# Hybrid layer: gated linear attention, state-space mixer, product-key experts

A Trainium2 kernel in Tile, and a series of changes to it. Each change is traced through the code, then its result is given.

The kernel takes 512 tokens as four tiles of 128. `mixers` normalises and transposes them, multiplies by streamed weights as F32R hi/lo pairs in three matmuls (`mm3`), and runs a gated linear attention (`gla_*`) beside a state-space branch (`dts`, `conv`, `ssd_*`). `experts` selects experts by product keys. For the first three tiles (`TD` = 384) it walks 128 expert blocks in four chunks of 32: `u_part` fills a `ring` of 36 slots, `gunit` scales them by gate weights spread with one-hot matmuls, and `hprep` splits them for the output matmuls; the last tile's rows are gathered by GpSimd DMAs. Each tag owns a fixed number of slots, and Tile derives the semaphores from the recorded reads and writes.

## The inputs

The reference program's inputs, by name, type and shape:

~~~text
x: float32 [1, 512, 1024]
norm_mix_w: float32 [1, 1024]
w_in: float32 [1, 1024, 2840]
gla_w_gate2: float32 [1, 16, 256]
gla_b_gate: float32 [1, 256]
gla_norm_w: float32 [1, 128]
ssd_conv_w: float32 [1, 4, 768]
ssd_conv_b: float32 [1, 768]
ssd_dt_bias: float32 [1, 8]
ssd_a_log: float32 [1, 8]
ssd_d: float32 [1, 8]
ssd_norm_w: float32 [1, 512]
w_out: float32 [1, 1024, 1024]
norm_ffn_w: float32 [1, 1024]
peer_w_query: float32 [1, 1024, 2048]
peer_sub_keys: float32 [1, 8, 2, 128, 128]
peer_u: float32 [1, 16384, 1024]
peer_v: float32 [1, 16384, 1024]
norm_final_w: float32 [1024]
~~~

## The kernel

This version passes the check below. Parts that the changes do not touch are left out, as marked.

~~~python
from contextlib import ExitStack
import concourse.bass as bass
import concourse.tile as tile
from concourse import mybir
from concourse._compat import with_exitstack
F32 = mybir.dt.float32
F32R = mybir.dt.float32r
F16 = mybir.dt.float16
BF = mybir.dt.bfloat16
F8 = mybir.dt.float8e4
I32 = mybir.dt.int32
U32 = mybir.dt.uint32
AF = mybir.ActivationFunctionType
OP = mybir.AluOpType
AX = mybir.AxisListType
D = 1024
L = 512
NT = L // 128
EPS = 1e-6
NEG = -1e30
RING = 36
GT = NT - 1
TD = GT * 128
NPU = 3
UQ = (4, 9, 14)
def bc(ap, axis, n):
    shape = list(ap.shape)
    shape.insert(axis, n)
    ix = tuple([slice(None)] * axis + [None])
    return ap[ix].to_broadcast(shape)
class Stream:
    def __init__(s, y, c, nm, src, nraw):
        s.y, s.c, s.nm, s.src, s.nraw, s.raw, s.parts = y, c, nm, src, nraw, {}, {}
        s.nl = s.ns = 0
        s.first = s.pair()
    def pair(s):
        return [s.c.tile([128, 512], F32R, name=s.nm + x, bufs=3) for x in "hl"]
    def loads(s, upto):
        while s.nl <= min(upto, len(s.src) - 1):
            s.raw[s.nl] = s.c.tile([128, 1024], F32, name=s.nm + "r", bufs=s.nraw)
            s.y.load(s.raw[s.nl], s.src[s.nl])
            s.nl += 1
    def split(s, upto, pool=False):
        while s.ns <= min(upto, 2 * len(s.src) - 1):
            i, k = divmod(s.ns, 2)
            hi, lo = s.pair() if s.ns else s.first
            s.y.split(hi, lo, s.raw[i][:, k * 512:(k + 1) * 512], pool)
            s.parts[s.ns] = hi, lo
            if k:
                s.raw.pop(i)
            s.ns += 1
class Layer:
    def __init__(self, ctx, tc, a, out, probe=None):
        self.tc, self.nc, self.a, self.out = tc, tc.nc, a, out
        dr = ctx.enter_context(tc.tile_pool(name="dr", bufs=1, space=bass.MemoryType.DRAM))
        self.hd = [dr.tile([128, D], F32, name=f"hd{t}") for t in range(NT)]
        self.n2d = dr.tile([128, D], F32, name="n2d")
        self.V, self.S, self.T, self.G = tc.nc.vector, tc.nc.scalar, tc.nc.tensor, tc.nc.gpsimd
        self.probe = probe or (lambda n, t: None)
        self.keep = ctx.enter_context(tc.tile_pool(name="keep", bufs=1))
        self.cst = ctx.enter_context(tc.tile_pool(name="cst", bufs=1))
        self.ps = ctx.enter_context(tc.tile_pool(name="ps", bufs=1, space=bass.MemoryType.PSUM))
    def load(self, out, in_):
        return self.nc.sync.dma_start(out, in_)
    def act(self, out, in_, f, **k):
        return self.S.activation(out, in_, f, **k)
    def table(self, name):
        self.S.preload_act_table_set(name)
    def tt(self, out, x, y, op):
        return self.V.tensor_tensor(out, x, y, op=op)
    def stt(self, out, x, s, y, op0, op1, **k):
        return self.V.scalar_tensor_tensor(out, x, s, y, op0=op0, op1=op1, **k)
    def split(self, hi, lo, src, pool=False):
        self.act(hi, src, AF.Copy)
        (self.G if pool else self.V).tensor_tensor(lo, src, hi.bitcast(F32), op=OP.subtract)
    def mm3(self, out, lhi, llo, rhi, rlo, start, stop):
        T = self.T
        T.matmul(out, lhi, rhi, start=start, stop=False)
        T.matmul(out, lhi, rlo, start=False, stop=False)
        T.matmul(out, llo, rhi, start=False, stop=stop)
    def consts(self):
        c, a, V = self.cst, self.a, self.V
        self.ident = c.tile([128, 128], F32, name="ident")
        self.eps = c.tile([128, 1], F32, name="eps")
        V.memset(self.eps, EPS)
        self.mhalf = c.tile([128, 1], F32, name="mhalf")
        V.memset(self.mhalf, -0.5)
    def rstd_tok(self, pool, junk, h, name, dve=False):
        v = pool.tile([128, 4], F32, name=name, bufs=4)
        if dve:
            self.stt(junk, h, 1.0, h, OP.mult, OP.mult, accum_out=v[:, 0:1])
        else:
            self.act(junk, h, AF.Square, accum_out=v[:, 0:1])
        self.V.tensor_scalar(v[:, 1:2], v[:, 0:1], 1.0 / D, EPS, op0=OP.mult, op1=OP.add)
        self.G.tensor_tensor(v[:, 2:3], v[:, 1:2], self.mhalf, op=OP.pow)
        return v[:, 2:3]
    def mixers(self):
# ... lines 98 to 100 left out
        c = ctx.enter_context(tc.tile_pool(name="mx", bufs=1))
        cr_ctx = ExitStack()
        cr = cr_ctx.enter_context(tc.tile_pool(name="mxr", bufs=1, side="right"))
        ident = self.ident
        def pt(shape=(128, 512)):
            return ps.tile(list(shape), F32, name="pm", tag="pm", bufs=8)
        def b4(dt=F32, shape=(128, 1024)):
            return c.tile(list(shape), dt, name="b4", tag="b4", bufs=29)
        def tp(shape=(128, L)):
            return cr.tile(list(shape), F32, name="tp", tag="tp", bufs=11)
        def nt():
            return self.keep.tile([128, 8, L], F32R, name="nT", tag="nT", bufs=2)
# ... lines 113 to 115 left out
        def ahead(i, nl=None, ns=None):
            nl, ns = look if nl is None else (nl, ns)
            while seen[0] <= min(i + nl, len(blocks) - 1):
                j = seen[0]
                raws[j] = cr.tile([128, 1024], F32, name="wraw", tag="wraw", bufs=3)
# ... lines 121 to 127 left out
        def wblock(i):
            if 9 < i and look[1] < 7:
                look[:] = look[0] + 1, look[1] + 1
            ahead(i)
            return parts.pop(i)
# ... lines 133 to 139 left out
        wmix = c.tile([128, 8], F32, name="wmix")
        load(wmix, a["w_norm_mix"])
        m64 = tp()
        raws[0] = cr.tile([128, 1024], F32, name="wraw", tag="wraw", bufs=3)
# ... lines 144 to 146 left out
        def cload(name, shape, dt=F32):
            t = c.tile(list(shape), dt, name=name)
            load(t, a[name])
            return t
        wg2 = c.tile([48, 256], F32, name="wg2")
# ... lines 152 to 167 left out
        R = tp()
        V.memset(R, 0.0)
        on128 = c.tile([128, 128], F32, name="on128")
        V.memset(on128, 1.0 / 128)
        on256 = c.tile([128, 128], F32, name="on256")
        V.memset(on256, 1.0 / 256)
        q = c.tile([128, 4, 128], F32, name="att")
        V.memset(q, 0.0)
        ATT = [q, q]
        self.table("natural_log_exp_and_others")
        def square(t):
            v = c.tile([128, 4], F32, name="rs1", bufs=4)
            if t == 2:
                stt(b4(), xs[t], 1.0, xs[t], OP.mult, OP.mult, accum_out=v[:, 0:1])
            else:
                act(b4(), xs[t], AF.Square, accum_out=v[:, 0:1])
            return v
        def power(v):
            V.tensor_scalar(v[:, 1:2], v[:, 0:1], 1.0 / D, EPS, op0=OP.mult, op1=OP.add)
            self.G.tensor_tensor(v[:, 2:3], v[:, 1:2], self.mhalf, op=OP.pow)
        def scale(t, half, on_act):
            x, r = xs[t][:, half * 512:half * 512 + 512], vs_[t][:, 2:3]
            if on_act:
                act(x, x, AF.Copy, scale=r)
            else:
                V.tensor_scalar(x, x, r, None, op0=OP.mult)
        vs_ = [None] * 4
        vs_[0] = square(0)
        power(vs_[0])
        vs_[1] = square(1)
        scale(0, 0, True)
        scale(0, 1, False)
        power(vs_[1])
        vs_[2] = square(2)
        power(vs_[2])
        scale(1, 0, True)
        scale(1, 1, False)
        vs_[3] = square(3)
        scale(2, 0, False)
        power(vs_[3])
        scale(2, 1, False)
        scale(3, 0, True)
        scale(3, 1, False)
        nTh, nTl = nt(), nt()
        nh, nl = [nTh[:, dc, :] for dc in range(8)], [nTl[:, dc, :] for dc in range(8)]
        px = [pt() for _ in range(8)]
        for t in range(NT):
            for dc in range(8):
                T.transpose(px[dc][:, t * 128:(t + 1) * 128], xs[t][:, dc * 128:(dc + 1) * 128], ident)
        for dc in range(8):
            if dc == 0:
# ... lines 219 to 221 left out
            if dc == 4:
                ahead(0, 3, 1)
        negm = c.tile([128, 128], BF, name="negm")
        identb = c.tile([128, 128], BF, name="identb")
        V.tensor_copy(negm, negm0)
        V.tensor_copy(identb, ident)
        selE = c.tile([8, 4, 128], F32, name="selE")
        for j in range(4):
            V.tensor_copy(selE[:, j, :].rearrange("p (g n) -> p g n", g=2), bc(ident[0:8, j:j + 5:4], 2, 64))
        cmask = c.tile([128, 128], U32, name="cmask")
        V.tensor_copy(cmask, cm0)
        nblk = [0]
        def proj():
            hi, lo = wblock(nblk[0])
            nblk[0] += 1
            p = pt()
            for dc in range(8):
                s = slice(dc * 128, dc * 128 + 128)
                self.mm3(p, hi[:, s], lo[:, s], nh[dc], nl[dc], dc == 0, dc == 7)
            return p
# ... lines 242 to 244 left out
        EG, ENG = [], []
        eg_ = b4(F32, (128, 2, L))
        eng_ = b4(F32, (128, 2, L))
        def gate(b):
            p = pt()
            T.matmul(p, wg2[32:48, b * 128:(b + 1) * 128], g0[32:48, :], start=True, stop=True)
            mn, ab = tp(), tp()
            V.tensor_scalar(mn, p, bg[:, b:b + 1], 0.0, op0=OP.add, op1=OP.min)
            act(ab, p, AF.Abs, bias=bg[:, b:b + 1])
            act(ab, ab, AF.Exp, scale=-1.0)
            act(ab, ab, AF.Ln, bias=1.0)
            tt(mn, mn, ab, OP.subtract)
            cs = tp()
            V.tensor_tensor_scan(cs, m64, mn, 0.0, OP.mult, OP.add)
            e, en = eg_[:, b, :], eng_[:, b, :]
            act(e, cs, AF.Exp, scale=1.0 / 16)
            act(en, cs, AF.Exp, scale=-1.0 / 16)
            EG.append(e)
            ENG.append(en)
        ac, ea = c.tile([8, L], F32, name="acum"), c.tile([8, L], F32, name="ea")
        def dts():
            w8 = lambda: tp((8, L))
            zab, u, ln, e1 = w8(), w8(), w8(), w8()
            act(zab, g0[0:8, :], AF.Abs, bias=dtb)
            act(e1, zab, AF.Exp, scale=-1.0)
            V.tensor_scalar(u, e1, 1.0, None, op0=OP.add)
            act(ln, u, AF.Ln)
            inv = w8()
            act(inv, ln, AF.Exp, scale=-1.0)
            t1 = w8()
            stt(t1, u, 1.0, e1, OP.subtract, OP.subtract)
            tt(t1, t1, inv, OP.mult)
            tt(ln, ln, t1, OP.subtract)
            V.tensor_scalar(zab, g0[0:8, :], dtb, 0.0, op0=OP.add, op1=OP.max)
            dt8 = R[0:8, :]
            tt(dt8, zab, ln, OP.add)
            aneg = c.tile([8, 1], F32, name="aneg")
            act(aneg, alog, AF.Exp)
            V.tensor_scalar(u, dt8, aneg, -1.0, op0=OP.mult, op1=OP.mult)
            V.tensor_tensor_scan(ac, m128, u, 0.0, OP.mult, OP.add)
            V.tensor_scalar(R[32:40, :], ac, -1.0, None, op0=OP.mult)
            ac3 = ac.rearrange("p (a b) -> p a b", b=128)
            tt(e1.rearrange("p (a b) -> p a b", b=128), ac3[:, :, 127:128].to_broadcast([8, NT, 128]), ac3, OP.subtract)
            act(e1, e1, AF.Exp)
            act(ea, ac, AF.Exp)
            tt(R[64:72, :], e1, dt8, OP.mult)
        RT = c.tile([128, NT, 128], F32, name="RT")
        dtT = lambda t: RT[:, t, 0:8]
        nacT = lambda t: RT[:, t, 32:40]
        dwT = lambda t: RT[:, t, 64:72]
        def dts2():
            p = pt()
            for t in range(NT):
                T.transpose(p[:, t * 128:(t + 1) * 128], R[:, t * 128:(t + 1) * 128], ident)
            act(RT, p.rearrange("p (t n) -> p t n", t=NT), AF.Copy)
        kin_, kend_, qin_ = b4(F32, (128, 2, L)), b4(F32, (128, 2, L)), b4(F32, (128, 2, L))
        KI, KE, QI = [[t[:, 0, :], t[:, 1, :]] for t in (kin_, kend_, qin_)]
        dec = c.tile([128, 2, 8], F32, name="gdec")
        def kout(b, p):
            tt(KI[b], p, ENG[b], OP.mult)
            eg3 = EG[b].rearrange("p (a b) -> p a b", b=64)
            tt(KE[b].rearrange("p (a b) -> p a b", b=64), KI[b].rearrange("p (a b) -> p a b", b=64),
               eg3[:, :, 63:64].to_broadcast([128, 8, 64]), OP.mult)
            V.tensor_copy(dec[:, b, :], eg3[:, :, 63])
        pk0 = proj()
# ... lines 310 to 322 left out
        for i in range(4):
            hi, lo = wblock(nblk[0])
            nblk[0] += 1
            for t in range(NT):
                s = slice(t * 128, (t + 1) * 128)
                for k in range(2):
                    dc = 2 * i + k
                    f = slice(k * 512, k * 512 + 512)
                    self.mm3(pv[t], nh[dc][:, s], nl[dc][:, s], hi[:, f], lo[:, f], dc == 0, dc == 7)
        dts2()
        vt_ = [b4(F32, (128, 2, 512)) for _ in range(2)]
        vtok = [vt_[t // 2][:, t % 2, :] for t in range(NT)]
        for t in range(NT):
            act(vtok[t], pv[t], AF.Copy)
        SP, ket_, po_, pm_ = {0: None}, {}, {}, {}
        def gla_a(t):
            ts = slice(t * 128, (t + 1) * 128)
            p = pt()
            for b in range(2):
                T.transpose(p[:, b * 128:(b + 1) * 128], KE[b][:, ts], ident)
            ket = c.tile([128, 2, 128], F32, name="ket", bufs=2)
            act(ket, p[:, :256].rearrange("p (b n) -> p b n", b=2), AF.Copy)
            ket_[t] = ket
            pa = [pt(), pt()]
            for h in range(4):
                b, par = h // 2, h % 2
                r = slice(par * 64, par * 64 + 64)
                T.matmul(pa[par][:, b * 128:(b + 1) * 128], KI[b][r, ts], QI[b][r, ts], start=True, stop=True)
            at = ATT[t % 2]
            cmb = bc(cmask, 1, 2)
            for par in range(2):
                V.copy_predicated(at.rearrange("p (b e) n -> p b e n", e=2)[:, :, par, :], cmb,
                                  pa[par][:, :256].rearrange("p (b n) -> p b n", b=2))
        def gla_b(t):
            ket, at = ket_.pop(t), ATT[t % 2]
            for cc in range(2):
                ch = 2 * t + cc
                if ch == 7:
                    break
                r = slice(cc * 64, cc * 64 + 64)
                st = pt()
                for h in range(4):
                    b, par = h // 2, h % 2
                    T.matmul(st[par * 64:par * 64 + 64, b * 128:(b + 1) * 128], ket[r, b, par * 64:par * 64 + 64],
                             vtok[t][r, h * 128:(h + 1) * 128], start=True, stop=True)
                Sn, S = c.tile([128, 2, 128], F32, name="Sg", bufs=4), SP[ch]
                if S is None:
                    act(Sn, st[:, :256].rearrange("p (b n) -> p b n", b=2), AF.Copy)
                else:
                    for b in range(2):
                        stt(Sn[:, b, :], S[:, b, :], dec[:, b, ch:ch + 1], st[:, b * 128:(b + 1) * 128],
                            OP.mult, OP.add)
                SP[ch + 1] = Sn
# ... lines 376 to 392 left out
        SG, SZ, XB = [], [], {}
# ... lines 394 to 409 left out
        def gla_m(t):
            pm = pt()
            T.matmul(pm, on128, sq_.pop(t), start=True, stop=True)
            act(gme[t], pm, AF.Identity, bias=self.eps)
        def rsq(me, tmp):
            r0, r2 = tmp
            act(r0, me, AF.Ln)
            act(r0, r0, AF.Exp, scale=-0.5)
            act(r2, r0, AF.Square)
            stt(r2, r2, -0.5, me, OP.mult, OP.mult)
            stt(me, r2, 1.5, r0, OP.add, OP.mult)
        MG = {}
        def gla_d(i):
            rsq(gme_[i], (b4(F32, (128, 2, 512)), b4(F32, (128, 2, 512))))
            og = mgf[i]
            tt(og, og, gme_[i], OP.mult)
            hi, lo = b4(F32R, (128, 2, 4, 128)), b4(F32R, (128, 2, 4, 128))
            self.split(hi, lo, og.rearrange("p t (k n) -> p t k n", k=4))
            for t in range(2):
                MG[2 * i + t] = hi[:, t], lo[:, t]
# ... lines 430 to 433 left out
        def gout(b):
            p = proj()
            SG.append(sg_[b // 2][:, b % 2, :])
            act(SG[b], p, AF.Silu)
        def zout(b):
            p = proj()
            SZ.append(sz_[b // 2][:, b % 2, :])
            act(SZ[b], p, AF.Silu)
        late = []
        def flush():
            while late:
                act(*late.pop(0), AF.Silu)
        def conv(b):
            p = proj()
            acc = tp()
            act(acc, p, AF.Identity, scale=cw[:, b, 3:4], bias=cb[:, b:b + 1])
            for k in (2, 1, 0):
                sh = 3 - k
                stt(acc[:, sh:], p[:, :L - sh], cw[:, b, k:k + 1], acc[:, sh:], OP.mult, OP.add)
            flush()
            XB[b] = xb_[b // 2][:, b % 2, :]
            late.append((XB[b], acc))
        LM, CE, DEC, XT, Sd, yy = {}, {}, {}, {}, {0: None}, {}
        def ssd_a(t):
            ts = slice(t * 128, (t + 1) * 128)
            px = pt()
            for b in range(4):
                T.transpose(px[:, b * 128:(b + 1) * 128], XB[b][:, ts], ident)
            lm = b4(F32, (128, 8, 128))
            for g in range(2):
                p = pt()
                for j in range(4):
                    h = 4 * g + j
                    T.matmul(p[:, j * 128:(j + 1) * 128], ident[0:8, h:h + 1].to_broadcast([8, 128]), ac[:, ts],
                             start=j == 0, stop=False, skip_group_check=True)
                T.matmul(p, identb, bc(negm, 1, 4), start=False, stop=True, skip_group_check=True)
                for j in range(4):
                    h = 4 * g + j
                    act(lm[:, h, :], p[:, j * 128:(j + 1) * 128], AF.Exp, bias=nacT(t)[:, h:h + 1])
            LM[t] = lm
            p = pt()
            for j in range(4):
                T.matmul(p[:, j * 128:(j + 1) * 128], selE[:, j, :], ea[:, ts], start=True, stop=True)
            ce = tp((128, 4, 128))
            p3 = p.rearrange("p (j l) -> p j l", j=4)
            tt(ce, p3, bc(XB[5][:, ts], 1, 4), OP.mult)
            de = c.tile([128, 4], F32, name="de", bufs=2)
            V.tensor_copy(de, p3[:, :, 127])
            CE[t], DEC[t] = ce, de
            px3 = px.rearrange("p (h n) -> p h n", h=8)
            xdt, xdw = tp((128, 8, 64)), None
            tt(xdt, px3, bc(dtT(t), 2, 64), OP.mult)
            if t < NT - 1:
                xdw = tp((128, 8, 64))
                tt(xdw, px3, bc(dwT(t), 2, 64), OP.mult)
            pb = None
            if t < NT - 1:
                pb = pt()
                T.transpose(pb[:, :128], XB[4][:, ts], ident)
                bt = c.tile([128, 128], F32, name="bt", bufs=2)
                act(bt, pb[:, :128], AF.Copy)
                pb = bt
            psc = [pt(), pt()]
            for g in range(2):
                r = slice(g * 64, g * 64 + 64)
                T.matmul(psc[g][:, :128], XB[4][r, ts], XB[5][r, ts], start=True, stop=True)
                tt(lm[:, 4 * g:4 * g + 4, :], lm[:, 4 * g:4 * g + 4, :], bc(psc[g][:, :128], 1, 4), OP.mult)
            XT[t] = xdt, xdw, pb
        def ssd_b(t):
            ts = slice(t * 128, (t + 1) * 128)
            xdt, xdw, bt = XT.pop(t)
            lm, ce, S = LM.pop(t), CE.pop(t), Sd[t]
            py = [pt(), pt()]
            for h in range(8):
                g, j = h // 4, h % 4
                r = slice(g * 64, g * 64 + 64)
                o = py[g][(j % 2) * 64:(j % 2) * 64 + 64, (j // 2) * 128:(j // 2) * 128 + 128]
                T.matmul(o, xdt[:, h, :], lm[:, h, :], start=True, stop=S is None)
                if S is not None:
                    T.matmul(o, S[r, j, :], ce[r, j, :], start=False, stop=True)
            if t < NT - 1:
                pst = pt()
                for g in range(2):
                    T.matmul(pst[g * 64:g * 64 + 64, :256], bt[:, g * 64:g * 64 + 64], xdw[:, 4 * g:4 * g + 4, :],
                             start=True, stop=True)
                pst3 = pst[:, :256].rearrange("p (j n) -> p j n", j=4)
                Sn = c.tile([128, 4, 64], F32, name="Sd", bufs=2)
                if S is None:
                    act(Sn, pst3, AF.Copy)
                else:
                    tt(Sn, S, bc(DEC[t], 2, 64), OP.mult)
                    tt(Sn, Sn, pst3, OP.add)
                Sd[t + 1] = Sn
            y = tp((128, 4, 128))
            for b in range(4):
                stt(y[:, b, :], XB[b][:, ts], dsk[:, b:b + 1], py[b // 2][:, (b % 2) * 128:(b % 2) * 128 + 128],
                    OP.mult, OP.add)
            for b in range(2):
                tt(y[:, 2 * b:2 * b + 2, :], y[:, 2 * b:2 * b + 2, :], sz_[b][:, :, ts], OP.mult)
            ysq = tp((128, 4, 128))
            act(ysq, y, AF.Square)
            yy[t] = y, ysq
        MS = {}
        def ssd_c(t):
            y, ysq = yy.pop(t)
            pn = pt()
            for g in range(2):
                for b in range(2):
                    T.matmul(pn[:, g * 128:g * 128 + 128], on256, ysq[:, 2 * g + b, :], start=b == 0, stop=b == 1)
            me, r0, r2 = tp((128, 256)), tp((128, 256)), tp((128, 256))
            act(me, pn[:, :256], AF.Identity, bias=self.eps)
            rsq(me, (r0, r2))
            for b in range(4):
                stt(y[:, b, :], y[:, b, :], snw[:, b:b + 1], me[:, (b // 2) * 128:(b // 2) * 128 + 128],
                    OP.mult, OP.mult)
            m = b4(F32R, (128, 2, 4, 128))
            self.split(m[:, 0], m[:, 1], y)
            MS[t] = m
        WO, PO = [], {}
        def op(t, half, cols=(0, 1)):
            if half == 0:
                PO[t] = [pt(), pt()]
            mh, ml = MG[t] if half == 0 else (MS[t][:, 0], MS[t][:, 1])
            for n in cols:
                ns = slice(n * 512, n * 512 + 512)
                for b in range(4):
                    hi, lo = WO[4 * half + b]
                    self.mm3(PO[t][n], mh[:, b, :], ml[:, b, :], hi[:, ns], lo[:, ns],
                             half == 0 and b == 0, half == 1 and b == 3)
        n2_ = {}
        wffn = b4()
        load(wffn, a["w_norm_ffn"].to_broadcast([128, D]))
        h_, rs_ = {}, {}
        def xload(t):
            h_[t] = b4()
            load(h_[t], a["x"][t])
        def hout_a(t):
            p, h = PO.pop(t), h_[t]
            for n in range(2):
                ns = slice(n * 512, n * 512 + 512)
                tt(h[:, ns], p[n], h[:, ns], OP.add)
            rs_[t] = self.rstd_tok(c, b4(), h, "rs2")
        def hout_b(t):
            h = h_.pop(t)
            load(self.hd[t], h)
            n2 = b4()
            stt(n2, h, rs_.pop(t), wffn, OP.mult, OP.mult)
            if t == GT:
                load(self.n2d, n2)
# ... lines 583 to 588 left out
        def hout(t):
            hout_a(t)
            hout_b(t)
# ... lines 592 to 603 left out
        def wo(n):
            for _ in range(n):
                WO.append(wblock(23 + len(WO)))
# ... lines 607 to 689 left out
    def stream(self):
        a = self.a
        self.right = ExitStack()
        c = self.right.enter_context(self.tc.tile_pool(name="exr", bufs=1, side="right", reuse_waits="tile"))
# ... lines 694 to 703 left out
        self.kr = self.kright.enter_context(self.tc.tile_pool(name="tkr", bufs=1, side="right", reuse_waits="tile"))
        self.skT = self.kr.tile([128, 16, 128], F32, name="k8", tag="k8", bufs=1)
        self.load(self.skT, a["sub_keys"])
    def rhs_part(self, p, cols, pool):
        i, dc = divmod(self.upos, 8)
        k, q = divmod(dc, 4)
# ... lines 710 to 716 left out
        if q == 3:
            self.us.parts.pop(2 * i + k)
    def rhs(self, p, cols, pool):
        for _ in range(8):
            self.rhs_part(p, cols, pool)
    def experts(self):
# ... lines 723 to 726 left out
        c = ctx.enter_context(tc.tile_pool(name="ex", bufs=1, reuse_waits="tile"))
        NE, CH, RS = 128, 32, RING
        tsd = slice(0, TD)
        def pt():
            return ps.tile([128, 512], F32, name="pm", tag="pm", bufs=8)
        ring = c.tile([128, RS, TD], F32, name="ring")
# ... lines 733 to 735 left out
        kp = kctx.enter_context(tc.tile_pool(name="tk", bufs=1, reuse_waits="tile"))
        skT = self.skT
        it128 = c.tile([128, 128], F16, name="bb", tag="bb", bufs=2)
        G.iota(it128, pattern=[[1, 128]], base=0, channel_multiplier=0, allow_small_or_imprecise_dtypes=True)
        itx = c.tile([128, 128, 16], F16, name="n2a", tag="n2a", bufs=1)
        G.iota(itx, pattern=[[1, 128], [0, 16]], base=0, channel_multiplier=0, allow_small_or_imprecise_dtypes=True)
        itc = c.tile([128, CH, 16], F16, name="itc")
        G.iota(itc, pattern=[[1, CH], [0, 16]], base=0, channel_multiplier=0, allow_small_or_imprecise_dtypes=True)
        tops = kp.tile([128, NT, 16, 16], F32, name="tops")
        topi = kp.tile([128, NT, 16, 16], U32, name="topi")
        qT = {}
        def query(b):
            p = pt()
            self.rhs(p, slice(0, L), True)
            q = kp.tile([128, L], F32, name="qT", bufs=2)
            act(q, p, AF.Copy)
            qT[b] = q
        def scores(b):
            q = qT.pop(b)
            p = pt()
            for t in range(NT):
                T.matmul(p[:, t * 128:(t + 1) * 128], q[:, t * 128:(t + 1) * 128], skT[:, b, :], start=True, stop=True)
            s = kp.tile([128, NT, 128], F32, name="sc", bufs=3)
            act(s, p.rearrange("p (t n) -> p t n", t=NT), AF.Copy)
            self.top16([(tops[:, t, b, :], topi[:, t, b, :], s[:, t, :]) for t in range(NT)])
        bs = kp.tile([128, NT, 8, 16], F32, name="bs")
        bp = kp.tile([128, NT, 8, 16], U32, name="bp")
        tif = kp.tile([128, NT, 8, 2, 16], F16, name="tif")
        CAND = ((0, 1, 16, 0), (1, 3, 8, 16), (4, 4, 4, 40), (8, 8, 1, 56))
        def pairs(h):
            jobs = []
            ca = kp.tile([128, NT, 64], F32, name="ca", bufs=2)
            for a0, n, w, o in CAND:
                tt(ca[:, :, o:o + n * w].rearrange("p t (a b) -> p t a b", b=w),
                   bc(tops[:, :, 2 * h, a0:a0 + n], 3, w), bc(tops[:, :, 2 * h + 1, 0:w], 2, n), OP.add)
            for t in range(NT):
                jobs.append((bs[:, t, h, :], bp[:, t, h, :], ca[:, t]))
            self.top16(jobs)
        itj = kp.tile([128, 16, 16], F16, name="itj")
        G.iota(itj, pattern=[[1, 16], [0, 16]], base=0, channel_multiplier=0, allow_small_or_imprecise_dtypes=True)
        its = kp.tile([128, 16, 16], F16, name="its")
# ... lines 777 to 779 left out
        IX, TIE = {}, {}
        CF = []
        def first_keys():
            ti = topi.rearrange("p t (h e) k -> p t h e k", e=2)
            tid = kp.tile([128, NT, 8, 16], F16, name="sc", bufs=3)
            V.tensor_copy(tif[:, :, :, 1, :], ti[:, :, :, 1, :])
            V.tensor_copy(tid, ti[:, :, :, 0, :])
            V.tensor_copy(tif[:, :, :, 0, 0:1], tid[:, :, :, 0:1])
            tt(tif[:, :, :, 0, 1:], tid[:, :, :, 1:], tid[:, :, :, :15], OP.subtract)
        def places():
            f = lambda x: x.rearrange("p t h k -> p (t h k)")
            tmp = lambda dt: kp.tile([128, NT * 128], dt, name="sc", bufs=3)
            x, y, m = tmp(F16), tmp(F16), tmp(U32)
            cf = kp.tile([128, 2, NT, 8, 16], F16, name="tops")
# ... lines 794 to 804 left out
        def ties(t):
            x = (kp if t % 2 else self.kr).tile([128, 2, 8, 16, 16], F16, name="k8", tag="k8", bufs=1)
            for e in range(2):
                for g in (slice(0, 4), slice(4, 8)):
                    pieces.append((t, x[:, e, g], bc(tif[:, t, g, e, :], 3, 16)))
            TIE[t] = x
        pieces = []
        PP = (1, 5)
        def piece():
            t, o, i = pieces.pop(0)
            if t < 0:
                self.S.activation(o, i, AF.Copy, saturate=False)
            else:
                act(o, i, AF.Copy)
        def select(t):
            while any(p[0] == t for p in pieces):
                piece()
            ii = kp.tile([128, 2, 8, 16], F32, name="ii", bufs=2)
            for e in range(2):
                oh = c.tile([128, 8, 16, 16], F16, name="gat", tag="gat", bufs=3)
# ... lines 825 to 830 left out
        def gates0():
            mx = kp.tile([128, NT, 8], F32, name="mxs")
            V.tensor_copy(mx, bs[:, :, :, 0])
            tt(bs, bs, bc(mx, 3, 16), OP.subtract)
        def gates1():
            act(bs, bs, AF.Exp)
        def gates2():
            sm = kp.tile([128, 2, NT, 8], F32, name="sm")
            V.tensor_reduce(sm[:, 0], bs, axis=AX.X, op=OP.add)
            V.reciprocal(sm[:, 1], sm[:, 0])
            tt(bs, bs, bc(sm[:, 1], 3, 16), OP.mult)
        i1s = c.tile([128, TD], F16, name="i1s")
        i2s = c.tile([128, TD], F16, name="i2s", tag="i2s", bufs=1)
        gs = c.tile([128, 2, TD], F16, name="gs")
        SC = float(2 ** 14)
        flat = lambda x: x.rearrange("p h k -> p (h k)")
        SPR = {}
        def spread(t):
            ii, g = IX.pop(t), bs[:, t]
            p = pt()
            T.transpose(p[:, 0:128], flat(ii[:, 0]), ident)
            T.transpose(p[:, 128:256], flat(ii[:, 1]), ident)
            T.transpose(p[:, 256:384], flat(g), ident)
            act(gs[:, 0, t * 128:(t + 1) * 128], p[:, 256:384], AF.Copy, scale=SC)
            SPR[t] = p
        def spread2(t):
            p = SPR.pop(t)
            s = slice(t * 128, (t + 1) * 128)
            V.tensor_copy(i2s[:, s], p[:, 128:256])
            V.tensor_copy(i1s[:, s], p[:, 0:128])
            stt(gs[:, 1, s], p[:, 256:384], SC, gs[:, 0, s], OP.mult, OP.subtract)
        nu = [NPU]
        up = [None]
        def u_part(i, pool=False):
            e = nu[0]
            if e >= NE:
                return
            if i == 0:
                up[0] = pt()
            self.rhs_part(up[0][:, :TD], tsd, pool or e < RS)
            if i in PP and pieces and pieces[0][0] >= 0:
                piece()
            if i == 7:
                act(ring[:, e % RS, :], up[0][:, :TD], AF.Gelu)
                nu[0] += 1
        def u_run(n):
            for _ in range(n):
                for i in range(8):
                    u_part(i)
# ... lines 880 to 919 left out
        idx = c.tile([128, 128], I32, name="idx")
        gt0 = c.tile([128, 128], F32, name="gt0")
# ... lines 922 to 926 left out
        ap = ctx.enter_context(tc.tile_pool(name="oneh", bufs=1, reuse_waits="tile"))
        NU = TD // 16
        A = [ap.tile([128, 16, 128], F8, name=f"A{i}") for i in range(NU)]
        conv = []
        def onehot(i, direct):
            w = i2s[:, i * 16:(i + 1) * 16]
            if direct:
                V.tensor_tensor(A[i], bc(it128, 1, 16), bc(w, 2, 128), op=OP.is_equal, saturate=False)
            else:
                m = c.tile([128, 128, 16], F16, name="gat", tag="gat", bufs=3)
                tt(m, itx, bc(w, 1, 128), OP.is_equal)
                conv.append((A[i], m.rearrange("p k t -> p t k")))
        def convert(n=99):
            while conv and n > 0:
                a_, m = conv.pop(0)
                for g in (slice(0, 8), slice(8, 16)):
                    pieces.append((-1, a_[:, g], m[:, g]))
            while pieces and n > 0:
                piece()
                n -= 1
        NA, DIRECT = 24, (1, 3)
        parts, na = 8 * (CH - nu[0]), 0
        for i in range(parts):
# ... lines 950 to 952 left out
            u_part(i % 8)
            if i > 23 and i % 8 in (1, 3, 6):
                convert(1)
        ng = [0]
        pend = []
        def gather():
            j = ng[0]
            if j < 256:
                ng[0] += 1
                src = a["u"] if j < 128 else a["v"]
                r = c.tile([128, D], F32, name="gat", tag="gat", bufs=3)
                k = j % 128
                G.indirect_dma_start(out=r, out_offset=None, in_=src,
                                     in_offset=bass.IndirectOffsetOnAxis(ap=idx[:, k:k + 1], axis=0))
                pend.append((j, r))
            if len(pend) > (2 if j < 256 else 0):
                use(*pend.pop(0))
        def use(j, r):
            k = j % 128
            if j < 128:
                stt(r, r, 1.0, n2, OP.mult, OP.mult, accum_out=dots[:, k:k + 1])
                if j == 127:
                    act(gw, dots, AF.Gelu)
                    tt(gw, gw, gt0, OP.mult)
                    acc[0] = c.tile([128, D], F32, name="n2a", tag="n2a", bufs=1)
                    load(acc[0], self.hd[GT])
            else:
                stt(acc[0], r, gw[:, k:k + 1], acc[0], OP.mult, OP.add)
        BT = {}
        EQ = {}
        def beq(ch, u):
            if u >= NU:
                return
            if u == 0 and ch:
                V.tensor_scalar(i1s, i1s, -float(CH), None, op0=OP.add)
            EQ[u] = c.tile([128, CH, 16], F16, name="eq", bufs=2)
            tt(EQ[u], bc(i1s[:, u * 16:u * 16 + 16], 1, CH), itc, OP.is_equal)
        def bmul(u):
            if u >= NU:
                return
            BT[u] = c.tile([128, 2, CH, 16], F16, name="bb", tag="bb", bufs=2)
            tt(BT[u], bc(EQ.pop(u), 1, 2), bc(gs[:, :, u * 16:u * 16 + 16], 2, CH), OP.mult)
        def bprep(ch):
            beq(ch, 0)
            beq(ch, 1)
            bmul(0)
        def gunit(ch, u):
            beq(ch, u + 2)
            bmul(u + 1)
            bb = BT.pop(u)
            p = pt()
            p3 = p.rearrange("p (t k) -> p t k", t=16)
            for t in range(16):
                w = A[u][:, t, :]
                T.matmul(p3[:, t, :], w, bb[:, 0, :, t], start=True, stop=False)
                T.matmul(p3[:, t, :], w, bb[:, 1, :, t], start=False, stop=True)
            lo = (ch * CH) % RS
            n1 = min(CH, RS - lo)
            for s0, k0, n in ((lo, 0, n1), (0, n1, CH - n1)):
                if n:
                    r = ring[:, s0:s0 + n, u * 16:u * 16 + 16].rearrange("p k t -> p t k")
                    tt(r, p3[:, :, k0:k0 + n], r, OP.mult)
        HT = {}
        def hprep(e, cols=slice(0, TD)):
            if e >= NE:
                return
            if cols.start == 0:
                HT[e] = [c.tile([128, TD], F32R, name=n, bufs=2) for n in ("hh", "hl")]
            hh, hl = HT[e]
            self.split(hh[:, cols], hl[:, cols], ring[:, e % RS, cols])
        NCH = NE // CH
        W = RS - CH
        kind = [0 if e % CH >= CH - W and e // CH + 1 < NCH else 1 if e + RS < NE else 2 for e in range(NE)]
        last = min(kind.count(2), 27)
        plan = [0]
        for e in range(NE):
            n = kind[:e + 1].count(1)
            m = kind[:e + 1].count(2)
            plan.append((256 - last) * n // kind.count(1) + min(m, last))
        vs.loads(1)
        bprep(0)
        todo = [i for _ in range(nu[0], RS) for i in range(8)]
        per = len(todo)
        for u in range(NU):
            if na < NU and u % 2 == 0:
                onehot(na, False)
                na += 1
            gunit(0, u)
            while len(todo) > per - (u + 1) * per // NU:
                u_part(todo.pop(0))
            convert(2)
            if u == NU - 6:
                vs.split(1, True)
            if u % 8 == 7:
                hprep(0, slice(16 * (u - 7), 16 * (u + 1)))
        n2 = c.tile([128, D], F32, name="n2a", tag="n2a", bufs=1)
        load(n2, self.n2d)
        dots = gw = c.tile([128, 128], F32, name="i2s", tag="i2s", bufs=1)
# ... lines 1051 to 1053 left out
        def final():
            nv = lambda: c.tile([128, 4], F32, name="rs3", bufs=4)
            hf = [slice(0, 512), slice(512, 1024)]
            junk = [c.tile([128, D], F32, name="gat", tag="gat", bufs=3), c.tile([128, D], F32, name="vr", bufs=2)]
            v = [nv() for _ in range(4)]
            def products(t):
                s = slice(t * 128, t * 128 + 128)
                for n in range(2):
                    for e in (NE - 2, NE - 1):
                        self.mm3(pv[t][n], HT[e][0][:, s], HT[e][1][:, s], *vs.parts[2 * e + n], False, e == NE - 1)
            def residual(t, n):
                h = hs[t][:, hf[n]]
                stt(h, pv[t][n], 1.0 / SC, h, OP.mult, OP.add)
                square(t, n)
            def square(t, n):
                act(junk[t % 2][:, hf[n]], hs[t][:, hf[n]], AF.Square, accum_out=v[t][:, n:n + 1])
            def weight(t, n, eng):
                eng.tensor_tensor(hs[t][:, hf[n]], hs[t][:, hf[n]], wf[:, hf[n]], op=OP.mult)
            def mean(t):
                V.tensor_scalar(v[t][:, 2:3], v[t][:, 0:1], EPS * D, None, op0=OP.add)
                V.tensor_scalar(v[t][:, 0:1], v[t][:, 1:2], v[t][:, 2:3], 1.0 / D, op0=OP.add, op1=OP.mult)
            def power(t):
                G.tensor_tensor(v[t][:, 3:4], v[t][:, 0:1], self.mhalf, op=OP.pow)
            def scale(t):
                stt(hs[t], hs[t], v[t][:, 3:4], wf, OP.mult, OP.mult)
                load(self.out[t], hs[t])
# ... lines 1080 to 1108 left out
        for e in range(NE):
            ch, k = divmod(e, CH)
            win = k >= CH - W and ch + 1 < NCH
            todo = []
            tail = k == CH - 1
            if win:
                i0, i1 = [0, 7, 14, 20, 24][k - CH + W:k - CH + W + 2]
                todo = [(lambda u=u, ch=ch: gunit(ch + 1, u)) for u in range(i0, i1)]
                if i0 == 0:
                    bprep(ch + 1)
            else:
                todo = [gather] * (plan[e + 1] - plan[e])
            slots = 4 if tail else 7
            pos = [(2 * i + 1) * slots // max(1, 2 * len(todo)) for i in range(len(todo))]
            def fill(i, todo=todo, pos=pos):
                while pos and pos[0] <= i:
                    pos.pop(0)
                    todo.pop(0)()
            vs.loads(e + 2)
            if e == NE - 2:
                hprep(e + 1)
                vs.split(2 * e + 2)
                vs.pair = us.pair
                vs.split(2 * e + 3)
                final()
                break
            hh, hl = HT.pop(e)
            def vgrp(n, t):
                s = slice(t * 128, t * 128 + 128)
                vh, vl = vs.parts[2 * e + n]
                self.mm3(pv[t][n], hh[:, s], hl[:, s], vh, vl, e == 0, e == NE - 1)
            for i in range(3):
                vgrp(0, i)
                if i == 2:
                    vs.parts.pop(2 * e)
                    vs.split(2 * e + 2, win)
                    if not tail:
                        hprep(e + 1)
                u_part(i, win)
                fill(i)
            u_part(3, win)
            for i in range(3):
                vgrp(1, i)
                if i == 2:
                    vs.parts.pop(2 * e + 1)
                    vs.split(2 * e + 3, win)
                u_part(4 + i, win)
                fill(3 + i)
                if i == 1 and tail:
                    hprep(e + 1)
            u_part(7, win)
            fill(6)
            if e == NE - 12:
                for t in (0, 1):
                    hs[t] = us.c.tile([128, D], F32, name="ur", bufs=2)
                    load(hs[t], self.hd[t])
            if e == NE - 4:
                while ng[0] < 256 or pend:
                    gather()
                vs.loads(NE - 1)
                wf = c.tile([128, D], F32, name="gat", tag="gat", bufs=3)
                load(wf, a["w_norm_final"].to_broadcast([128, D]))
                hs[2] = c.tile([128, D], F32, name="gat", tag="gat", bufs=3)
                load(hs[2], self.hd[2])
# ... lines 1173 to 1175 left out
    def top16(self, jobs):
        V = self.V
# ... lines 1178 to 1197 left out
    def fm(m):
        return [m[:, j:j + 128].reshape(8, 128, 128).transpose(1, 0, 2).reshape(128, 1024) for j in range(0, m.shape[1], 128)]
# ... lines 1200 to 1232 left out
def hybrid_layer(ctx, tc, a, out):
    ctx.enter_context(tc.manual_schedule())
    y = Layer(ctx, tc, a, out)
    y.consts()
    y.mixers()
    y.experts()
def kernel(**inputs):
# ... lines 1240 to 1245 left out
    for name, arr in data.items():
        arrays[f"in_{name}"] = arr
        a[name] = nc.dram_tensor(f"in_{name}", arr.shape, mybir.dt.from_np(arr.dtype), kind="ExternalInput").ap()
    out = nc.dram_tensor("out_0_dram", (NT, 128, D), F32, kind="ExternalOutput").ap()
# ... lines 1250 to 1254 left out
~~~

## The check

Each version is built for the chip and then run in the instruction-level simulator with its race detector on. The run must end, and the outputs must be finite and agree with the reference within bounds. A version can fail by a data race (a PSUM bank conflict among them), a semaphore race, a deadlock, NaN or inf, wrong values, a read of memory that it has not written, or a refusal by the build. The simulator fills memory that was never written with NaN and refuses most reads of bytes that still belong to an earlier tile. Tile gives a tile its slot at its first write; tiles of one tag take their slots in the order in which the code first writes them, while other ready work may be reordered; a deadlock over slots is found when the kernel is built.

## Change 1, to the kernel above

~~~diff
--- before.py
+++ after.py
@@ -225,9 +225,15 @@
         identb = c.tile([128, 128], BF, name="identb")
         V.tensor_copy(negm, negm0)
         V.tensor_copy(identb, ident)
-        selE = c.tile([8, 4, 128], F32, name="selE")
-        for j in range(4):
-            V.tensor_copy(selE[:, j, :].rearrange("p (g n) -> p g n", g=2), bc(ident[0:8, j:j + 5:4], 2, 64))
+        selE, selH = c.tile([40, 4, 128], F32R, name="selE"), c.tile([40, 8], F32R, name="selH")
+        V.memset(selE.bitcast(F32)[0:32], 0.0)
+        V.memset(selH.bitcast(F32)[0:32], 0.0)
+        for r in (0, 32):
+            rows = slice(r, r + 8)
+            V.tensor_copy(selH[rows], ident[rows, rows])
+            for j in range(4):
+                V.tensor_copy(selE[rows, j, :].rearrange("p (g n) -> p g n", g=2),
+                              bc(ident[rows, r + j:r + j + 5:4], 2, 64))
         cmask = c.tile([128, 128], U32, name="cmask")
         V.tensor_copy(cmask, cm0)
         nblk = [0]
@@ -261,7 +267,10 @@
             act(en, cs, AF.Exp, scale=-1.0 / 16)
             EG.append(e)
             ENG.append(en)
-        ac, ea = c.tile([8, L], F32, name="acum"), c.tile([8, L], F32, name="ea")
+        acs, eas = c.tile([40, L], F32R, name="acum"), c.tile([40, L], F32R, name="ea")
+        V.memset(acs.bitcast(F32)[0:32], 0.0)
+        V.memset(eas.bitcast(F32)[0:32], 0.0)
+        dl = []
         def dts():
             w8 = lambda: tp((8, L))
             zab, u, ln, e1 = w8(), w8(), w8(), w8()
@@ -281,12 +290,14 @@
             aneg = c.tile([8, 1], F32, name="aneg")
             act(aneg, alog, AF.Exp)
             V.tensor_scalar(u, dt8, aneg, -1.0, op0=OP.mult, op1=OP.mult)
+            ac, ea = w8(), w8()
             V.tensor_tensor_scan(ac, m128, u, 0.0, OP.mult, OP.add)
             V.tensor_scalar(R[32:40, :], ac, -1.0, None, op0=OP.mult)
             ac3 = ac.rearrange("p (a b) -> p a b", b=128)
             tt(e1.rearrange("p (a b) -> p a b", b=128), ac3[:, :, 127:128].to_broadcast([8, NT, 128]), ac3, OP.subtract)
             act(e1, e1, AF.Exp)
             act(ea, ac, AF.Exp)
+            dl.extend((ac, ea))
             tt(R[64:72, :], e1, dt8, OP.mult)
         RT = c.tile([128, NT, 128], F32, name="RT")
         dtT = lambda t: RT[:, t, 0:8]
@@ -330,6 +341,8 @@
                     f = slice(k * 512, k * 512 + 512)
                     self.mm3(pv[t], nh[dc][:, s], nl[dc][:, s], hi[:, f], lo[:, f], dc == 0, dc == 7)
         dts2()
+        self.split(acs[0:8], acs[32:40], dl[0])
+        self.split(eas[0:8], eas[32:40], dl[1])
         vt_ = [b4(F32, (128, 2, 512)) for _ in range(2)]
         vtok = [vt_[t // 2][:, t % 2, :] for t in range(NT)]
         for t in range(NT):
@@ -464,7 +477,7 @@
                 p = pt()
                 for j in range(4):
                     h = 4 * g + j
-                    T.matmul(p[:, j * 128:(j + 1) * 128], ident[0:8, h:h + 1].to_broadcast([8, 128]), ac[:, ts],
+                    T.matmul(p[:, j * 128:(j + 1) * 128], selH[:, h:h + 1].to_broadcast([40, 128]), acs[:, ts],
                              start=j == 0, stop=False, skip_group_check=True)
                 T.matmul(p, identb, bc(negm, 1, 4), start=False, stop=True, skip_group_check=True)
                 for j in range(4):
@@ -473,7 +486,7 @@
             LM[t] = lm
             p = pt()
             for j in range(4):
-                T.matmul(p[:, j * 128:(j + 1) * 128], selE[:, j, :], ea[:, ts], start=True, stop=True)
+                T.matmul(p[:, j * 128:(j + 1) * 128], selE[:, j, :], eas[:, ts], start=True, stop=True)
             ce = tp((128, 4, 128))
             p3 = p.rearrange("p (j l) -> p j l", j=4)
             tt(ce, p3, bc(XB[5][:, ts], 1, 4), OP.mult)
@@ -532,14 +545,14 @@
                 tt(y[:, 2 * b:2 * b + 2, :], y[:, 2 * b:2 * b + 2, :], sz_[b][:, :, ts], OP.mult)
             ysq = tp((128, 4, 128))
             act(ysq, y, AF.Square)
+            tt(ysq[:, 0:4:2, :], ysq[:, 0:4:2, :], ysq[:, 1:4:2, :], OP.add)
             yy[t] = y, ysq
         MS = {}
         def ssd_c(t):
             y, ysq = yy.pop(t)
             pn = pt()
             for g in range(2):
-                for b in range(2):
-                    T.matmul(pn[:, g * 128:g * 128 + 128], on256, ysq[:, 2 * g + b, :], start=b == 0, stop=b == 1)
+                T.matmul(pn[:, g * 128:g * 128 + 128], on256, ysq[:, 2 * g, :], start=True, stop=True)
             me, r0, r2 = tp((128, 256)), tp((128, 256)), tp((128, 256))
             act(me, pn[:, :256], AF.Identity, bias=self.eps)
             rsq(me, (r0, r2))
@@ -987,7 +1000,7 @@
                 V.tensor_scalar(i1s, i1s, -float(CH), None, op0=OP.add)
             EQ[u] = c.tile([128, CH, 16], F16, name="eq", bufs=2)
             tt(EQ[u], bc(i1s[:, u * 16:u * 16 + 16], 1, CH), itc, OP.is_equal)
-        def bmul(u):
+        def bmul(u, ch=0):
             if u >= NU:
                 return
             BT[u] = c.tile([128, 2, CH, 16], F16, name="bb", tag="bb", bufs=2)
@@ -998,7 +1011,7 @@
             bmul(0)
         def gunit(ch, u):
             beq(ch, u + 2)
-            bmul(u + 1)
+            bmul(u + 1, ch)
             bb = BT.pop(u)
             p = pt()
             p3 = p.rearrange("p (t k) -> p t k", t=16)
@@ -1019,7 +1032,7 @@
             if cols.start == 0:
                 HT[e] = [c.tile([128, TD], F32R, name=n, bufs=2) for n in ("hh", "hl")]
             hh, hl = HT[e]
-            self.split(hh[:, cols], hl[:, cols], ring[:, e % RS, cols])
+            self.split(hh[:, cols], hl[:, cols], ring[:, e % RS, cols], 2 * CH + CH - W < e < NE - CH)
         NCH = NE // CH
         W = RS - CH
         kind = [0 if e % CH >= CH - W and e // CH + 1 < NCH else 1 if e + RS < NE else 2 for e in range(NE)]
@@ -1114,8 +1127,6 @@
             if win:
                 i0, i1 = [0, 7, 14, 20, 24][k - CH + W:k - CH + W + 2]
                 todo = [(lambda u=u, ch=ch: gunit(ch + 1, u)) for u in range(i0, i1)]
-                if i0 == 0:
-                    bprep(ch + 1)
             else:
                 todo = [gather] * (plan[e + 1] - plan[e])
             slots = 4 if tail else 7
@@ -1152,6 +1163,8 @@
                 if i == 2:
                     vs.parts.pop(2 * e + 1)
                     vs.split(2 * e + 3, win)
+                if i == 0 and k == CH - W - 1 and ch + 1 < NCH:
+                    bprep(ch + 1)
                 u_part(4 + i, win)
                 fill(3 + i)
                 if i == 1 and tail:
~~~

The change feeds the decay matmuls F32R hi/lo pairs stacked in 40-row tiles, sums `ysq` pairs before `on256`, issues `bprep` earlier, and moves some `hprep` subtractions to GpSimd. Two things are to be checked: whether every row of `selE`, `selH`, `acs` and `eas` that a matmul reads is written first, and whether the `tp` slots can hold `ac` and `ea` until both `self.split` calls read them.

`V.memset(selE.bitcast(F32)[0:32], 0.0)` and its `selH` twin write rows 0 to 31. The loop over `r in (0, 32)` then writes rows 0 to 7 and 32 to 39, and fills all 128 columns as 2 × 64 for each of four `j`. `acs` and `eas` get zeros in rows 0 to 31, then each `self.split` writes rows 0 to 7 and 32 to 39. `ssd_a` is defined below those splits, so its reads follow them. All 40 rows are written, and column `h` of `selH` adds rows h and 32 + h, the high part and its remainder.

`tp` has 11 slots. `zab`, `ln`, `inv` and `t1` have their last reader no later than `tt(dt8, zab, ln, OP.add)`, which stands before the scan that first writes `ac`. So `ac` and `ea` can take slots that wait only for earlier lines. Beside `m64`, `R`, `u`, `e1` and a gate's `mn`, `ab`, `cs` they make nine of 11 in the printed lines.

`ysq[:, 2 * g, :]` holds its pair's sum. The GpSimd subtraction covers expert blocks 93 to 95 and touches only SBUF. `bprep(ch + 1)` at k = 27 follows all 24 units of chunk `ch`, so its `eq` and `bb` slots and its lowering of `i1s` wait only for earlier lines.

Verdict: it passes the check.

Result: the version passed the check.

## Change 2, on top of change 1

~~~diff
--- before.py
+++ after.py
@@ -1004,7 +1004,12 @@
             if u >= NU:
                 return
             BT[u] = c.tile([128, 2, CH, 16], F16, name="bb", tag="bb", bufs=2)
-            tt(BT[u], bc(EQ.pop(u), 1, 2), bc(gs[:, :, u * 16:u * 16 + 16], 2, CH), OP.mult)
+            eq, g = EQ.pop(u), gs[:, :, u * 16:u * 16 + 16]
+            if ch == NCH - 1 and u % 2:
+                for i, eng in ((1, G), (0, V)):
+                    eng.tensor_tensor(BT[u][:, i], eq, bc(g[:, i], 1, CH), op=OP.mult)
+            else:
+                tt(BT[u], bc(eq, 1, 2), bc(g, 2, CH), OP.mult)
         def bprep(ch):
             beq(ch, 0)
             beq(ch, 1)
@@ -1127,6 +1132,8 @@
             if win:
                 i0, i1 = [0, 7, 14, 20, 24][k - CH + W:k - CH + W + 2]
                 todo = [(lambda u=u, ch=ch: gunit(ch + 1, u)) for u in range(i0, i1)]
+                if i0 == 0:
+                    bprep(ch + 1)
             else:
                 todo = [gather] * (plan[e + 1] - plan[e])
             slots = 4 if tail else 7
@@ -1163,8 +1170,6 @@
                 if i == 2:
                     vs.parts.pop(2 * e + 1)
                     vs.split(2 * e + 3, win)
-                if i == 0 and k == CH - W - 1 and ch + 1 < NCH:
-                    bprep(ch + 1)
                 u_part(4 + i, win)
                 fill(3 + i)
                 if i == 1 and tail:
~~~

The change divides `bmul` for odd units of the last chunk between GpSimd and VectorE, and returns `bprep(ch + 1)` to the start of the window. Two things are to be checked: whether both halves of `BT[u]` hold the products of the single multiply before the matmuls read them, and whether the slots of `EQ` and `BT` are released in an order that both engine queues can follow.

`NCH` is 128 / 32 = 4, so the divided path is taken for chunk 3 and odd units 1 to 23. There GpSimd writes `BT[u][:, 1]` and VectorE writes `BT[u][:, 0]`, each [128, 32, 16], as `eq` times `g[:, i]` repeated over `CH`. The single `tt` multiplies the same `eq` by plane i into plane i, and `eq` is 0 or 1, so the products are equal and exact. The matmuls read `bb[:, 0, :, t]` and `bb[:, 1, :, t]`, so Tile makes them wait for both engines.

`eq` and `bb` have two slots each. `gunit(ch, u)` puts `EQ[u + 2]` where `EQ[u]` was, whose readers in `bmul(u)` were issued earlier; `BT[u + 1]` takes the slot of `BT[u - 1]`, whose 32 matmuls belong to the preceding `gunit`. The Trainium skill's PSUM page calls the VectorE and GpSimd queues strict FIFO; since each of these waits points to an earlier line, neither queue stands behind its own successor. `bprep(ch + 1)` runs before the first `fill` of step k = 28, after the chunk's own 24 units were issued.

Verdict: it passes the check.

Result: the version passed the check.

## Change 3, on top of change 2

~~~diff
--- before.py
+++ after.py
@@ -1132,8 +1132,6 @@
             if win:
                 i0, i1 = [0, 7, 14, 20, 24][k - CH + W:k - CH + W + 2]
                 todo = [(lambda u=u, ch=ch: gunit(ch + 1, u)) for u in range(i0, i1)]
-                if i0 == 0:
-                    bprep(ch + 1)
             else:
                 todo = [gather] * (plan[e + 1] - plan[e])
             slots = 4 if tail else 7
@@ -1170,6 +1168,8 @@
                 if i == 2:
                     vs.parts.pop(2 * e + 1)
                     vs.split(2 * e + 3, win)
+                if i == 0 and k == CH - W - 1 and ch + 1 < NCH:
+                    bprep(ch + 1)
                 u_part(4 + i, win)
                 fill(3 + i)
                 if i == 1 and tail:
~~~

The change issues `bprep(ch + 1)` in the second half of the step before the window, instead of at the window's first step. Two things are to be checked: whether `i1s` is lowered exactly once per chunk, after the previous chunk's last `beq` has read it, and whether the `EQ` and `BT` tiles written early get slots that no pending `gunit` or GpSimd multiply needs.

`bprep(ch + 1)` now stands under `k == CH - W - 1`, k = 27, with `ch + 1 < NCH`: steps 27, 59 and 91, one for each of chunks 1, 2 and 3. `i1s` is lowered only in `beq` with `u == 0` and a non-zero chunk, and only `bprep` passes u = 0. The last `beq` of chunk `ch` is `beq(ch, 23)`, from `gunit(ch, 21)`. That unit was issued in the startup loop for chunk 0, and in steps 31 and 63 for chunks 1 and 2. So `i1s` drops by 32 once per chunk, after those readers.

`eq` and `bb` have two slots each. When `bprep` comes, the chunk's `EQ[22]` and `EQ[23]` have their readers in `bmul(22)` and `bmul(23)`, and `BT[22]` and `BT[23]` have theirs in the matmuls of `gunit(ch, 22)` and `gunit(ch, 23)`, all issued before. `bprep` takes both `eq` slots and one `bb` slot, and `bmul(1)` takes the other. GpSimd multiplies belong to chunk 3, issued in steps 92 to 95, after the last `bprep` at step 91; none is pending at any `bprep`.

Verdict: it passes the check.

Result: the version passed the check.

## Change 4, on top of change 2

~~~diff
--- before.py
+++ after.py
@@ -1016,7 +1016,7 @@
             bmul(0)
         def gunit(ch, u):
             beq(ch, u + 2)
-            bmul(u + 1, ch)
+            bmul(u + 1)
             bb = BT.pop(u)
             p = pt()
             p3 = p.rearrange("p (t k) -> p t k", t=16)
@@ -1037,7 +1037,7 @@
             if cols.start == 0:
                 HT[e] = [c.tile([128, TD], F32R, name=n, bufs=2) for n in ("hh", "hl")]
             hh, hl = HT[e]
-            self.split(hh[:, cols], hl[:, cols], ring[:, e % RS, cols], 2 * CH + CH - W < e < NE - CH)
+            self.split(hh[:, cols], hl[:, cols], ring[:, e % RS, cols])
         NCH = NE // CH
         W = RS - CH
         kind = [0 if e % CH >= CH - W and e // CH + 1 < NCH else 1 if e + RS < NE else 2 for e in range(NE)]
@@ -1132,8 +1132,6 @@
             if win:
                 i0, i1 = [0, 7, 14, 20, 24][k - CH + W:k - CH + W + 2]
                 todo = [(lambda u=u, ch=ch: gunit(ch + 1, u)) for u in range(i0, i1)]
-                if i0 == 0:
-                    bprep(ch + 1)
             else:
                 todo = [gather] * (plan[e + 1] - plan[e])
             slots = 4 if tail else 7
@@ -1170,6 +1168,8 @@
                 if i == 2:
                     vs.parts.pop(2 * e + 1)
                     vs.split(2 * e + 3, win)
+                if i == 0 and k == CH - W - 1 and ch + 1 < NCH:
+                    bprep(ch + 1)
                 u_part(4 + i, win)
                 fill(3 + i)
                 if i == 1 and tail:
~~~

The change leaves `bmul` on its default `ch`, puts the whole `hprep` subtraction back on VectorE, and issues `bprep(ch + 1)` in the step before the window. Two things are to be checked: whether `bmul` with its default `ch` fills both halves of every `BT[u]`, and whether the early `bprep` finds free `EQ` and `BT` slots and lowers `i1s` once per chunk, after its earlier readers.

`gunit` calls `bmul(u + 1)` and `bprep` calls `bmul(0)`, so `ch` is 0 in every call. `NCH - 1` is 3, so `if ch == NCH - 1 and u % 2:` is false each time and the `else` line runs: one `tt` of `bc(eq, 1, 2)` and `bc(g, 2, CH)` on VectorE, shape [128, 2, 32, 16]. Both planes of every `BT[u]` are written by that one instruction, before the matmuls read them.

`bprep(ch + 1)` runs at k = 27, in steps 27, 59 and 91. Chunk `ch` issued all its 24 units in the startup loop or in steps 31 and 63 and before. The readers of its last `EQ` pair are therefore issued, as are the matmuls on its last two `BT` tiles. The two `eq` slots and two `bb` slots wait only for earlier lines. `i1s` is lowered in `beq` at `u == 0`, which only `bprep` reaches, so once each for chunks 1 to 3 and after `beq(ch, 23)`.

`hprep` for expert blocks 93 to 95 now subtracts on VectorE from slots 21 to 23. Chunk 3's units scale slots 24 to 35 and 0 to 19, so those slots stay as scaled.

Verdict: it passes the check.

Result: the version passed the check.
